# Two-layer transformer trunk with differential attention, latent attention and squared-ReLU MLPs

A Trainium2 kernel in Tile, and a series of changes to it. Each change is traced through the code, then its result is given.

The kernel runs 512 tokens through a differential-attention layer, an MLP, a latent-attention layer and a second MLP, keeping the residual in `res` with features on partitions up to the last down projection. Each fp32 matmul operand is split into a high and a low float32r part, and `mm3` adds three TensorE passes into a PSUM bank. `Weights` streams weight units from DRAM through four raw and three split buffers, while `Filler`, `Later` and `Weave` interleave projection steps, delayed evacuations and attention tasks when the program is traced. Tagged pools hand each tile a slot at its first write, and the framework derives semaphores from the reads and writes of each tile. In the opening `nc.kept` also holds the compute instructions in program order.

## The inputs

The reference program's inputs, by name, type and shape:

~~~text
x: float32 [1, 512, 1024]
attn_norm_g: float32 [2, 1024]
w_qkv_a: float32 [1, 1024, 3072]
lambda_q1: float32 [1, 64]
lambda_k1: float32 [1, 64]
lambda_q2: float32 [1, 64]
lambda_k2: float32 [1, 64]
subln_g: float32 [1, 128]
w_o_a: float32 [1, 1024, 1024]
kv_in_norm_g: float32 [1024]
w_dkv: float32 [1024, 320]
kv_norm_g: float32 [256]
w_ukv: float32 [256, 2048]
w_dq: float32 [1, 1024, 384]
q_norm_g: float32 [1, 384]
w_uq: float32 [1, 384, 1536]
w_o_b: float32 [1, 1024, 1024]
mlp_norm_g: float32 [2, 1024]
w_up: float32 [2, 1024, 4096]
w_down: float32 [2, 4096, 1024]
final_norm_g: float32 [1024]
~~~

## The kernel

This version passes the check below.

~~~python
import math
from contextlib import ExitStack
import numpy as np
import concourse.bass as bass
import concourse.tile as tile
from concourse import mybir
from concourse._compat import with_exitstack
F32 = mybir.dt.float32
F32R = mybir.dt.float32r
AF = mybir.ActivationFunctionType
ALU = mybir.AluOpType
P = 128
T = 512
NT = T // P
D = 1024
KD = D // P
DFF = 4096
NH = 8
HD = 64
EPS = 1e-6
SUBLN_EPS = 1e-5
LAMBDA_INIT = 0.8 - 0.6 * math.exp(-0.3 * 0)
SCALE_A = HD ** -0.5
SCALE_B = (128 + 64) ** -0.5
MASKED = -1e30
G_ATTN_A, G_ATTN_B, G_MLP_A, G_MLP_B, G_KVIN, G_KV, G_Q, G_SUB = 0, 8, 16, 24, 32, 40, 42, 45
G_ROWS = 46
class Engines:
    class Ordered:
        def __init__(self, owner, engine):
            self.owner, self.engine = owner, engine
        def __getattr__(self, name):
            op = getattr(self.engine, name)
            if name == "dma_start" or not self.owner.kept:
                return op
            def call(*args, **kw):
                return self.owner.tc.keep_in_program_order(op(*args, **kw))
            return call
    def __init__(self, tc):
        self.tc, self.kept = tc, False
        self.sync = tc.nc.sync
        self.vector, self.scalar, self.tensor, self.gpsimd = (
            self.Ordered(self, e) for e in (tc.nc.vector, tc.nc.scalar, tc.nc.tensor, tc.nc.gpsimd))
class Weights:
    RAW, DEPTH = 4, 3
    def __init__(self, nc, pool, size):
        self.nc, self.pool, self.size = nc, pool, size
        self.specs, self.raws, self.parts = [], [], []
        self.taken = self.split = 0
        self.eng = nc.vector
    def add(self, name, shape, loads, cols=None, outs=None, eng=None):
        self.specs.append((name, shape, loads, cols, outs, eng or self.eng))
        return len(self.specs) - 1
    def tile(self, dt, name, tag, shape, bufs):
        n = shape[1] * shape[2]
        assert n <= self.size, (name, shape)
        t = self.pool.tile([P, self.size], dt, name=name, tag=tag, bufs=bufs)
        return t[:, :n].rearrange("p (a b) -> p a b", b=shape[2])
    def load(self, upto):
        while len(self.raws) < min(upto, len(self.specs)):
            name, shape, loads, *_ = self.specs[len(self.raws)]
            raw = self.tile(F32, name + "r", "raw", shape, self.RAW)
            for to, src in loads:
                self.nc.sync.dma_start(raw[to], src)
            self.raws.append(raw)
    def prep_h(self, upto):
        while len(self.parts) < min(upto, len(self.specs)):
            n = len(self.parts)
            self.load(n + 1)
            name, shape, _, cols, outs, eng = self.specs[n]
            to = (P, shape[1], cols or shape[2])
            h = self.tile(F32R, name + "h", "wh", to, self.DEPTH)
            l = self.tile(F32R, name + "l", "wl", to, self.DEPTH)
            for d, v in outs or [(lambda t: t, lambda t: t)]:
                self.nc.scalar.copy(d(h), v(self.raws[n]))
            self.parts.append((h, l))
    def prep(self, upto):
        self.prep_h(upto)
        while self.split < min(upto, len(self.specs)):
            n = self.split
            name, shape, _, cols, outs, eng = self.specs[n]
            h, l = self.parts[n]
            for d, v in outs or [(lambda t: t, lambda t: t)]:
                eng.tensor_sub(d(l), v(self.raws[n]), d(h).bitcast(F32))
            self.raws[n] = None
            self.split += 1
            self.load(n + 1 + self.RAW)
    def get(self, n):
        assert n == self.taken, (n, self.taken, self.specs[n][0])
        self.taken += 1
        self.prep(n + 1)
        got, self.parts[n] = self.parts[n], None
        return got
    def ahead(self):
        self.prep(self.taken + 1)
class Filler:
    def __init__(self, jobs):
        self.gen = self.chain(jobs)
        self.left = sum(c for c, _ in jobs)
        self.debt = 0.0
    @staticmethod
    def chain(jobs):
        for _, job in jobs:
            yield from job()
    def pull(self, us):
        self.debt += us
        while self.debt > 0:
            c = next(self.gen, None)
            if c is None:
                self.left = self.debt = 0.0
                return
            self.debt -= c
            self.left -= c
    def drain(self):
        self.pull(1e9)
class Later:
    def __init__(self):
        self.now, self.count, self.due = 0.0, 0, []
    def add(self, us, fn):
        self.count += 1
        self.due.append((self.now + us, self.count, fn))
        self.due.sort(key=lambda d: d[:2])
    def spent(self, us):
        self.now += us
        while self.due and self.due[0][0] <= self.now:
            self.due.pop(0)[2]()
    def flush(self):
        while self.due:
            self.due.pop(0)[2]()
class Weave:
    def __init__(self):
        self.active = []
    def tick(self, share, fill):
        n = max(1, len(self.active))
        for t in list(self.active):
            if next(t, StopIteration) is StopIteration:
                self.active.remove(t)
            else:
                fill.pull(share / n)
        if not self.active:
            fill.pull(share)
    def run(self, tasks, per, fill, settle=0):
        ticks = len(tasks) * per
        n = 0
        while n < ticks or settle and self.active:
            if n % per == 0 and n < ticks:
                self.active.insert(0, tasks[n // per])
            self.tick(fill.left / max(1, ticks + settle - n), fill)
            n += 1
        fill.drain()
def side(jobs, task, every):
    fill = Filler(jobs)
    while next(task, StopIteration) is not StopIteration:
        fill.pull(every)
    fill.drain()
ALL = slice(None)
UNIT = 1152
PASS = 0.000422
SPACE = 0.7
ROPE_US = 6.5
WARM = (9, 8)
PER, LAG_P, LAG_T, LAG_O = 2, 1, 2, 2
LAG_N = (1, 1, 3, 1)
SETTLE_A, SETTLE_B = 8, 4
OP_TAGS = ("acc", "s", "acc", "s", "acc")
@with_exitstack
def trunk(ctx: ExitStack, tc: tile.TileContext, io: dict, out: bass.AP):
    nc = Engines(tc)
    PSUM = bass.MemoryType.PSUM
    const = ctx.enter_context(tc.tile_pool(name="const", bufs=1))
    wp = ctx.enter_context(tc.tile_pool(name="wp", bufs=1))
    ap = ctx.enter_context(tc.tile_pool(name="ap", bufs=1))
    ps = ctx.enter_context(tc.tile_pool(name="ps", bufs=1, space=PSUM))
    NBIG = 46
    BANKS = {"acc": 3, "s": 2, "tr": 2, "o": 1}
    def big(name, dt=F32):
        return ap.tile([P, T], dt, name=name, tag="big", bufs=NBIG)
    def small(name, n=8):
        return ap.tile([P, n], F32, name=name, tag="small", bufs=48)
    def bank(name, tag):
        return ps.tile([P, T], F32, name=name, tag=tag, bufs=BANKS[tag])
    def xs_set(name):
        t = [[ap.tile([P, 4, T], F32R, name=f"{name}{n}{m}", tag="xs", bufs=4) for m in "hl"] for n in range(2)]
        return t, [tuple(t[c // 4][m][:, c % 4, :] for m in range(2)) for c in range(KD)]
    W = Weights(nc, wp, UNIT)
    later = Later()
    def w_view(w, c0, n, k0, nk):
        return w.rearrange("(k p) m -> p k m", p=P)[:, k0:k0 + nk, c0:c0 + n]
    def w_unit(w, c0, n, k0, nk, name, **kw):
        return W.add(name, (P, nk, n), [((ALL,), w_view(w, c0, n, k0, nk))], **kw)
    def w_units(w, c0, n, name, k0=0, nk=KD, step=4):
        return [(w_unit(w, c0, n, k, min(step, k0 + nk - k), f"{name}_{k}"), k - k0, min(step, k0 + nk - k))
                for k in range(k0, k0 + nk, step)]
    def rsqrt_cols(dst, ms, eps, scale=None):
        n = ms.shape[1]
        e = small("rs_e", n)
        if scale is None:
            nc.vector.tensor_scalar_add(e, ms, eps)
        else:
            nc.vector.tensor_scalar(e, ms, scale, eps, op0=ALU.mult, op1=ALU.add)
        nc.gpsimd.tensor_tensor(dst, e, mhalf.to_broadcast([P, n]), op=ALU.pow)
    def transposes(dst, src_of, n=NT):
        for i in range(n):
            nc.tensor.transpose(dst[:, i * P:(i + 1) * P], src_of(i), ident)
    def row_wide(cols, name):
        wide = big(name + "_w")
        nc.vector.tensor_copy(wide.rearrange("p (i q) -> p i q", q=P),
                              cols.unsqueeze(2).to_broadcast([P, NT, P]))
        return wide
    def row_ps(wide, name):
        dst = bank(name + "_ps", "tr")
        transposes(dst, lambda i: wide[:, i * P:(i + 1) * P])
        return dst
    def split_into(h, l, src, scale=None):
        if scale is None:
            nc.scalar.copy(h, src)
            nc.vector.tensor_sub(l, src, h.bitcast(F32))
        else:
            nc.scalar.activation(h, src, AF.Copy, scale=scale)
            nc.vector.scalar_tensor_tensor(l, src, scale, h.bitcast(F32), op0=ALU.mult, op1=ALU.subtract)
    def split(src, name, scale=None):
        h, l = big(name + "h", F32R), big(name + "l", F32R)
        split_into(h, l, src, scale)
        return h, l
    def mm3(dst, a, b, start, stop):
        (ah, al), (bh, bl) = a, b
        nc.tensor.matmul(dst, ah, bh, start=start, stop=False)
        nc.tensor.matmul(dst, ah, bl, start=False, stop=False)
        nc.tensor.matmul(dst, al, bh, start=False, stop=stop)
        us = 3 * PASS * max(256, dst.shape[-1])
        later.spent(us)
        return us
    def sub(pair, *idx):
        return tuple(t[idx] for t in pair)
    def square_sum(src, accum, first):
        if first:
            nc.scalar.activation(accum, src, AF.Square)
        else:
            sq = big("sq")
            nc.scalar.activation(sq, src, AF.Square)
            nc.gpsimd.tensor_add(accum, accum, sq)
    def col_sums(src, dst, name):
        pair = split(src, name)
        yield
        d = bank(name + "ps", "tr")
        for i in range(NT):
            cols = slice(i * P, (i + 1) * P)
            nc.tensor.matmul(d[:, 2 * i:2 * i + 2], pair[0][:, cols], ones, start=True, stop=False)
            nc.tensor.matmul(d[:, 2 * i:2 * i + 2], pair[1][:, cols], ones, start=False, stop=True)
        nc.vector.tensor_copy(dst, d[:, 0:2 * NT:2])
    def project(units, xs, name, done, n_m=2):
        nk = sum(n for _, _, n in units)
        def job():
            dsts = [bank(f"{name}_{m}", "acc") for m in range(n_m)]
            for u, k0, n in units:
                w = W.get(u)
                for m in range(n_m):
                    for k in range(n):
                        yield mm3(dsts[m], sub(w, ALL, k, slice(m * P, (m + 1) * P)), xs[k0 + k],
                                  k0 + k == 0, k0 + k == nk - 1)
                        if m == k == 0:
                            W.ahead()
                    if k0 + n == nk:
                        done(m, dsts[m])
        return nk * n_m * 3 * PASS * T, job
    def values(units, wsel, xs, nk, rcol, got, name):
        def job(ws=None):
            if ws is None:
                ws = [(W.get(u), k0, n) for u, k0, n in units]
            for pr in range(2):
                vh, vl = big(f"{name}vh{pr}", F32R), big(f"{name}vl{pr}", F32R)
                dst = bank(f"{name}vps{pr}", "acc")
                for ii in range(2):
                    tok = slice((2 * pr + ii) * P, (2 * pr + ii + 1) * P)
                    for w, k0, n in ws:
                        for k in range(n):
                            yield mm3(dst[:, ii * 256:(ii + 1) * 256], sub(xs[k0 + k], ALL, tok),
                                      wsel(w, k), k0 + k == 0, k0 + k == nk - 1)
                for ii in range(2):
                    def part(ii=ii, dst=dst, vh=vh, vl=vl, pr=pr):
                        cols = slice(ii * 256, (ii + 1) * 256)
                        split_into(vh[:, cols], vl[:, cols], dst[:, cols], rcol[:, 2 * pr + ii:2 * pr + ii + 1])
                    later.add(ii * SPACE, part)
                got.append((vh, vl))
                W.ahead()
        return nk * NT * 3 * PASS * 256, job
    def v_of(got):
        return lambda hh: lambda j: sub(got[j // 2], ALL, slice((j % 2) * 256 + hh * P, (j % 2) * 256 + (hh + 1) * P))
    def out_proj(w, heads, h0, n, finish, name, tags=("acc",)):
        step = 2
        units = [w_unit(w, m * P, step * P, h0, n, f"{name}w{h0}{m}") for m in range(0, KD, step)]
        def job():
            for at, u in enumerate(units):
                wu = W.get(u)
                for m in range(step):
                    c = step * at + m
                    dst = bank(f"{name}{h0}{c}", tags[c % len(tags)])
                    for k in range(n):
                        yield mm3(dst, sub(wu, ALL, k, slice(m * P, (m + 1) * P)), heads[h0 + k], k == 0, k == n - 1)
                        if m == k == 0:
                            W.ahead()
                    nc.vector.tensor_add(res[:, c, :], dst, res[:, c, :])
                    if finish is not None:
                        finish(c)
        return n * KD * 3 * PASS * T, job
    HALVES = (slice(0, HD), slice(HD, P))
    def stack_q(t, name):
        got = []
        for c in range(2):
            own, other = HALVES[c], HALVES[1 - c]
            s = big(f"{name}s{c}", F32R)
            nc.scalar.copy(s[own, :], t[own, :])
            nc.vector.tensor_sub(s[other, :], t[own, :], s[own, :].bitcast(F32))
            got.append(s)
        return got
    def stack_k(t, name):
        rest = big(f"{name}l", F32R)
        got = []
        for c in range(2):
            own, other = HALVES[c], HALVES[1 - c]
            s = big(f"{name}d{c}", F32R)
            nc.scalar.copy(s[own, :], t[own, :])
            nc.vector.tensor_sub(rest[own, :], t[own, :], s[own, :].bitcast(F32))
            nc.vector.tensor_copy(s[other, :], s[own, :])
            got.append(s)
        return got, rest
    def mm2(dst, q, k, rest, c, tok, n, start):
        own = HALVES[c]
        nc.tensor.matmul(dst, q[:, tok], k[:, :n], start=start, stop=False)
        nc.tensor.matmul(dst, q[own, tok], rest[own, :n], start=False, stop=True)
        later.spent(2 * PASS * max(256, n))
    def rope(src, tabs, got, name, parts=split):
        cosr, sinr = tabs
        t, sw = big(name + "t"), big(name + "sw")
        def swap(b):
            o = (b ^ 1) * 32
            nc.scalar.copy(sw[b * 32:(b + 1) * 32, :], src[o:o + 32, :])
        def turn():
            nc.gpsimd.tensor_mul(sw, sw, sinr)
            nc.gpsimd.tensor_add(t, t, sw)
        for b in range(4):
            later.add(b * SPACE, lambda b=b: swap(b))
        later.add(SPACE, lambda: nc.vector.tensor_mul(t, src, cosr))
        later.add(4 * SPACE, turn)
        later.add(ROPE_US, lambda: got.append(parts(t, name)))
    def tables(rb, name):
        cosr, sinr = big(name + "c"), big(name + "s")
        nc.vector.tensor_mul(cosr, cos0, rb)
        nc.vector.tensor_mul(sinr, sin0, rb)
        return cosr, sinr
    def wait(ticks):
        for _ in range(ticks):
            yield
    def softmax_parts(s, i, scale, total, name):
        n = P * (i + 1)
        st = small(name + "st", 1)
        sm = big(name + "sm")
        nc.vector.tensor_tensor_reduce(
            sm[:, :n], s[:, :n], mask[:, T - n:], -scale, 3e38, ALU.add, ALU.min, st)
        nc.scalar.activation(sm[:, :n], sm[:, :n], AF.Exp, bias=st, scale=-1.0, accum_out=total)
        return sm
    class Head:
        def __init__(self, name, at, quarter, hh):
            self.name, self.at, self.quarter, self.hh = name, at, quarter, hh
            self.o = self.a = None
    def attend(hd, a, i):
        name, gq, ii = hd.name, i // 2, i % 2
        if ii == 0:
            hd.a = [ap.tile([P, 4, 2 * P], F32R, name=f"{name}at{n}{gq}", tag=f"at{n}", bufs=2) for n in "hl"]
        ath, atl = hd.a
        tr = bank(f"{name}tr{i}", "tr")
        transposes(tr, lambda j: a[:, j * P:(j + 1) * P], i + 1)
        cols = (ALL, slice(0, i + 1), slice(ii * P, (ii + 1) * P))
        src = tr[:, :(i + 1) * P].rearrange("p (j q) -> p j q", q=P)
        nc.scalar.copy(ath[cols], src)
        nc.vector.tensor_sub(atl[cols], src, ath[cols].bitcast(F32))
        if ii == 0:
            return
        yield from wait(LAG_O)
        if gq == 0:
            hd.o = bank(name + "o", "o")
        vs = hd.quarter.vs(hd.hh)
        for j in range(i + 1):
            lo = P if j == i else 0
            mm3(hd.o[:, gq * 2 * P + lo:(gq + 1) * 2 * P], vs(j), (ath[:, j, lo:], atl[:, j, lo:]), j == 0, j == i)
    def task_a(hd, i, heads):
        name, n, tok = hd.name, P * (i + 1), slice(i * P, (i + 1) * P)
        q, k = hd.quarter.qs[hd.hh], hd.quarter.ks[hd.hh]
        tot = small(name + "tot", 2)
        got = []
        for c in range(2):
            s = bank(f"{name}s{i}{c}", "s")
            mm2(s[:, :n], q[c], k[0][c], k[1], c, tok, n, True)
            got.append(softmax_parts(s, i, SCALE_A, tot[:, c:c + 1], f"{name}{i}{c}"))
        yield from wait(LAG_P)
        p0, p1 = got
        rc = small(name + "rc", 2)
        nc.vector.reciprocal(rc, tot)
        nc.vector.tensor_scalar(p1[:, :n], p1[:, :n], rc[:, 1:2], nlam, op0=ALU.mult, op1=ALU.mult)
        nc.vector.scalar_tensor_tensor(p0[:, :n], p0[:, :n], rc[:, 0:1], p1[:, :n], op0=ALU.mult, op1=ALU.add)
        yield from wait(LAG_T)
        yield from attend(hd, p0, i)
        if i < NT - 1:
            return
        yield from wait(LAG_N[0])
        osb = big(name + "osb")
        nc.scalar.copy(osb, hd.o)
        yield from wait(LAG_N[1])
        otok = bank(name + "otok", "tr")
        transposes(otok, lambda j: osb[:, j * P:(j + 1) * P])
        ss, r = small(name + "ss", 4), small(name + "r", 4)
        junk = big(name + "junk")
        for j in range(NT):
            cols = slice(j * P, (j + 1) * P)
            nc.scalar.activation(junk[:, cols], otok[:, cols], AF.Square, accum_out=ss[:, j:j + 1])
        rsqrt_cols(r, ss, SUBLN_EPS, 1.0 / P)
        yield from wait(LAG_N[2])
        wide = row_wide(r, name + "rb")
        yield from wait(LAG_N[3])
        rbo = row_ps(wide, name + "rb")
        nc.vector.scalar_tensor_tensor(osb, osb, gsub, rbo, op0=ALU.mult, op1=ALU.mult)
        heads[hd.at] = split(osb, name + "on")
    def task_b(hd, i, heads):
        name, n, tok = hd.name, P * (i + 1), slice(i * P, (i + 1) * P)
        qt = hd.quarter
        s = bank(f"{name}s{i}", "s")
        mm3(s[:, :n], sub(qt.qs[hd.hh], ALL, tok), sub(qt.ks[hd.hh], ALL, slice(0, n)), True, False)
        mm2(s[:, :n], qt.qr[0][hd.hh], *krs[0], hd.hh, tok, n, False)
        tot, rcp = small(name + "tot", 1), small(name + "rc", 1)
        p = softmax_parts(s, i, SCALE_B, tot, f"{name}{i}")
        yield from wait(LAG_P)
        nc.vector.reciprocal(rcp, tot)
        nc.vector.tensor_scalar_mul(p[:, :n], p[:, :n], rcp)
        yield from wait(LAG_T)
        yield from attend(hd, p, i)
        if i == NT - 1:
            yield from wait(LAG_N[0])
            heads[hd.at] = split(hd.o, name + "on")
    w_qkv = io["w_qkv_a"].rearrange("o d m -> (o d) m")
    w_oa = io["w_o_a"].rearrange("o d m -> (o d) m")
    w_dkv, w_ukv = io["w_dkv"], io["w_ukv"]
    w_dq = io["w_dq"].rearrange("o d m -> (o d) m")
    w_uq = io["w_uq"].rearrange("o d m -> (o d) m")
    w_ob = io["w_o_b"].rearrange("o d m -> (o d) m")
    class Quarter:
        def __init__(self):
            self.qs, self.ks, self.v = [], [], []
            self.vs = v_of(self.v)
            self.qr = []
    xs_a, xs_m0, xs_q, xs_kv, xs_m1 = [], [], [], [], []
    rt, heads_a, heads_b = [], [None] * NH, [None] * NH
    r0 = small("r0", 4)
    def qkv_jobs(qt, v_first):
        q = Quarter()
        def v_job():
            return values(w_units(w_qkv, 2 * D + 256 * qt, 256, f"wv{qt}"), lambda w, k: sub(w, ALL, k),
                          xs_a, KD, r0, q.v, f"va{qt}")
        jobs = [v_job()] if v_first else []
        if v_first:
            for u in range(2):
                W.specs[u] = W.specs[u][:-1] + (nc.vector,)
        for at, nm, got, parts in ((0, "q", q.qs, stack_q), (D, "k", q.ks, stack_k)):
            jobs.append(project(w_units(w_qkv, at + 256 * qt, 256, f"w{nm}{qt}"), xs_a, f"{nm}{qt}",
                                lambda m, dst, nm=nm, got=got, parts=parts: rope(dst, rt, got, f"{nm}{qt}{m}", parts)))
        if not v_first:
            jobs.append(v_job())
        return q, jobs
    def split_for(xm, gi, ssq):
        def finish(c):
            split_into(*xm[c], res[:, c, :], g(gi + c))
            square_sum(res[:, c, :], ssq[0], c == 0)
        return finish
    ssq_m0, ssq_b, ssq_m1 = [], [], []
    W.eng = nc.gpsimd
    quarters_a, fill_a = [], []
    q, first_a = qkv_jobs(0, True)
    quarters_a.append(q)
    for qt in range(3):
        q, js = qkv_jobs(qt + 1, False)
        quarters_a.append(q)
        fill_a.append(js)
    fill_a.append([out_proj(w_oa, heads_a, 0, 4, None, "oa")])
    W.eng = nc.vector
    last_a = [out_proj(w_oa, heads_a, 4, 4, split_for(xs_m0, G_MLP_A, ssq_m0), "oa", OP_TAGS)]
    r2b = []
    def hidden(w_up, xs, half, hid, name):
        def done(m, dst):
            a = big(name + "a")
            nc.scalar.activation(a, dst, AF.Relu)
            nc.vector.tensor_mul(a, dst, a)
            hid.append(split(a, name + "h"))
        return [project(w_units(w_up, half * 2048 + mp * 256, 256, f"{name}u{half}{mp}"), xs, f"{name}u{half}{mp}", done)
                for mp in range(8)]
    def down_features(w_dn, hid, half, finish, name):
        def done(mp, m, dst):
            c = 2 * mp + m
            t = big(name + "t")
            nc.vector.tensor_mul(t, dst, r2b[0])
            (nc.gpsimd if half == 0 else nc.vector).tensor_add(res[:, c, :], res[:, c, :], t)
            if finish is not None:
                finish(c)
        return [project(w_units(w_dn, mp * 256, 256, f"{name}d{half}{mp}", k0=16 * half, nk=16), hid, f"{name}d{half}{mp}",
                        lambda m, dst, mp=mp: done(mp, m, dst)) for mp in range(4)]
    def finish_b(c):
        split_into(*xs_q[c], res[:, c, :], g(G_ATTN_B + c))
        xs_kv.append(split(res[:, c, :], f"xkv{c}", g(G_KVIN + c)))
        square_sum(res[:, c, :], ssq_b[0], c == 0)
    hid0 = [[], []]
    up0, down0 = [None, None], [None, None]
    for half in range(2):
        up0[half] = hidden(io["w_up"][0], xs_m0, half, hid0[half], "m0")
        down0[half] = down_features(io["w_down"][0], hid0[half], half, finish_b if half else None, "m0")
    us, cs = [], []
    ssq_u, ssq_c = [], []
    krs, kr_raw, tkq = [], [], {}
    def u_done(m, dst):
        us.append(split(dst, f"u{m}", g(G_Q + m)))
        square_sum(dst, ssq_u[0], m == 0)
    def c_done(m, dst):
        cs.append(split(dst, f"c{m}", g(G_KV + m)))
        square_sum(dst, ssq_c[0], m == 0)
    dq = project(w_units(w_dq, 0, 384, "wdq", step=3), xs_q, "dq", u_done, n_m=3)
    dkv = project(w_units(w_dkv, 0, 256, "wdkv"), xs_kv, "dkv", c_done)
    twice = [(lambda t, b=b: t[:, :, b * HD:(b + 1) * HD], lambda t: t) for b in range(2)]
    kr_u = w_unit(w_dkv, 256, HD, 0, KD, "wkr", cols=P, outs=twice)
    krj = project([(kr_u, 0, KD)], xs_kv, "kr", lambda m, dst: rope(dst, tkq["k"], krs, "kr"), n_m=1)
    def kvq_jobs(qt):
        q = Quarter()
        def pairs(w, k, at):
            return sub(w, ALL, k, slice(at, at + P))
        def heads_mul(kind, units, sel, xin, nk, got, nm):
            def job():
                w = W.get(units)
                for hh in range(2):
                    dst = bank(f"{nm}{qt}{hh}", "acc")
                    for k in range(nk):
                        yield mm3(dst, pairs(w, k, sel(hh)), xin[k], k == 0, k == nk - 1)
                    if hh == 0:
                        W.ahead()
                    t = big(nm + "t")
                    nc.vector.tensor_mul(t, dst, tkq[kind])
                    got.append(split(t, f"{nm}{qt}{hh}"))
                if kind == "rq":
                    dst = bank(f"qr{qt}", "acc")
                    for k in range(nk):
                        yield mm3(dst, pairs(w, k, 2 * P), xin[k], k == 0, k == nk - 1)
                    rope(dst, tkq["q"], q.qr, f"qr{qt}", stack_q)
                else:
                    w4 = tuple(t.rearrange("p k (h m) -> p k h m", h=2) for t in w)
                    _, v = values(None, lambda w, k: sub(w, ALL, k, ALL, slice(P, 2 * P)), xin, nk, tkq["rc"], q.v, f"vb{qt}")
                    yield from v([(w4, 0, nk)])
            return (2 * nk + (nk if kind == "rq" else nk * 2)) * 3 * PASS * T, job
        outs = [
            (lambda t: t[:, :, 0:2 * P].rearrange("p k (h m) -> p k h m", h=2),
             lambda t: t.rearrange("p k (h m) -> p k h m", h=2)[:, :, :, 0:P]),
            (lambda t: t[:, :, 2 * P:3 * P].rearrange("p k (h m) -> p k h m", h=2),
             lambda t: t.rearrange("p k (h m) -> p k h m", h=2)[:, :, :, P:P + HD]),
        ]
        uq = w_unit(w_uq, 384 * qt, 384, 0, 3, f"wuq{qt}", outs=outs)
        ukv = w_unit(w_ukv, 512 * qt, 512, 0, 2, f"wukv{qt}")
        return q, [heads_mul("rq", uq, lambda hh: hh * P, us, 3, q.qs, "qn"),
                   heads_mul("rc_b", ukv, lambda hh: hh * 2 * P, cs, 2, q.ks, "kn")]
    W.eng = nc.gpsimd
    quarters_b, fill_b = [], []
    q, first_b = kvq_jobs(0)
    quarters_b.append(q)
    for qt in range(3):
        q, js = kvq_jobs(qt + 1)
        quarters_b.append(q)
        fill_b.append(js)
    fill_b.append([out_proj(w_ob, heads_b, 0, 4, None, "ob")])
    W.eng = nc.vector
    last_b = [out_proj(w_ob, heads_b, 4, 4, split_for(xs_m1, G_MLP_B, ssq_m1), "ob", OP_TAGS)]
    hid1 = [[], []]
    r2c = small("r2c", 4)
    rtok = []
    fss = const.tile([P, NT, 2], F32, name="fss")
    fr = const.tile([P, NT], F32, name="fr")
    out_d = out.rearrange("o (i p) d -> (o i) p d", p=P)
    def down_tokens(w_dn, hid, half, fc, last):
        units = [(w_unit(w_dn, fc * T, T, 16 * half + k, 2, f"m1d{half}{fc}_{k}"), k) for k in range(0, 16, 2)]
        tags = ("s", "s", "tr", "tr") if (half + fc) % 2 else ("acc", "acc", "acc", "o")
        late = 2 if last else 0
        def job():
            dsts = [bank(f"m1d{half}{fc}{i}", t) for i, t in enumerate(tags)]
            def mul(i, w, k):
                for kk in range(2):
                    yield mm3(dsts[i], sub(hid[k + kk], ALL, slice(i * P, (i + 1) * P)), sub(w, ALL, kk),
                              k + kk == 0, k + kk == 15)
            for u, k in units[:8 - late]:
                w = W.get(u)
                for i in range(NT):
                    yield from mul(i, w, k)
                    if i == 1:
                        W.ahead()
                    if k == 14:
                        token_done(i, dsts[i], half, fc)
            ws = [(W.get(u), k) for u, k in units[8 - late:]]
            for i in range(NT if late else 0):
                for w, k in ws:
                    yield from mul(i, w, k)
                token_done(i, dsts[i], half, fc)
        return 16 * NT * 3 * PASS * T, job
    def token_done(i, dst, half, fc):
        t = rtok[i][fc]
        nc.vector.scalar_tensor_tensor(t, dst, r2c[:, i:i + 1], t, op0=ALU.mult, op1=ALU.add)
        if half == 0:
            return
        junk = big("fjunk")
        nc.scalar.activation(junk, t, AF.Square, accum_out=fss[:, i, fc:fc + 1])
        if fc == 0:
            nc.gpsimd.tensor_mul(t, t, gfin[:, :T])
            return
        s = small("fs", 1)
        f = fr[:, i:i + 1]
        nc.vector.tensor_add(s, fss[:, i, 0:1], fss[:, i, 1:2])
        rsqrt_cols(f, s, EPS, 1.0 / D)
        o0 = rtok[i][0]
        nc.scalar.activation(o0, o0, AF.Copy, scale=f)
        nc.scalar.dma_start(out_d[i][:, :T], o0)
        nc.vector.scalar_tensor_tensor(t, t, f, gfin[:, T:], op0=ALU.mult, op1=ALU.mult)
        nc.sync.dma_start(out_d[i][:, T:], t)
    up1, down1 = [None, None], [None, None]
    for half in range(2):
        up1[half] = hidden(io["w_up"][1], xs_m1, half, hid1[half], "m1")
        down1[half] = [down_tokens(io["w_down"][1], hid1[half], half, fc, half == 1 and fc == 1) for fc in range(2)]
    x_d = io["x"].rearrange("o (i p) d -> (o i) p d", p=P)
    xt = [[big(f"xt{i}{n}") for n in range(2)] for i in range(NT)]
    def load_x(i, eng):
        for n in range(2):
            eng.dma_start(xt[i][n], x_d[i][:, n * T:(n + 1) * T])
    ident = const.tile([P, P], F32, name="ident")
    gcol = const.tile([P, G_ROWS], F32, name="gcol")
    cos0 = const.tile([P, T], F32, name="cos0")
    sin0 = const.tile([P, T], F32, name="sin0")
    mask = const.tile([P, T], F32, name="mask")
    lam4 = const.tile([P, 4, HD], F32, name="lam4")
    gfin = const.tile([P, D], F32, name="gfin")
    def gain_rows(to, *names):
        at = 0
        for name, n in names:
            src = io[name]
            if len(src.shape) == 2:
                src = src.rearrange("l d -> (l d)")
            nc.sync.dma_start(to[at:at + n, :], src.rearrange("(r p) -> r p", p=P))
            at += n
    def gain_cols(rows, n, at):
        gps = bank(f"gps{at}", "o")
        nc.tensor.transpose(gps[:, :n], rows, ident[:n, :n])
        nc.scalar.copy(gcol[:, at:at + n], gps[:, :n])
    def g(i):
        return gcol[:, i:i + 1]
    grow_attn = const.tile([16, P], F32, name="grow_attn")
    grow_rest = const.tile([G_ROWS - 16, P], F32, name="grow_rest")
    load_x(0, nc.sync)
    nc.scalar.dma_start(ident, io["c_ident"])
    gain_rows(grow_attn, ("attn_norm_g", 16))
    W.load(2)
    for i in range(1, NT):
        load_x(i, nc.sync)
    W.load(4)
    gain_rows(grow_rest, ("mlp_norm_g", 16), ("kv_in_norm_g", 8), ("kv_norm_g", 2), ("q_norm_g", 3), ("subln_g", 1))
    nc.sync.dma_start(cos0, io["c_cos"])
    nc.sync.dma_start(sin0, io["c_sin"])
    nc.sync.dma_start(mask, io["c_mask"])
    for n, name in enumerate(("lambda_q1", "lambda_k1", "lambda_q2", "lambda_k2")):
        nc.sync.dma_start(lam4[:, n, :], io[name].broadcast_to([P, HD]))
    nc.sync.dma_start(gfin, io["final_norm_g"].rearrange("(o d) -> o d", o=1).broadcast_to([P, D]))
    mhalf = const.tile([P, 1], F32, name="mhalf")
    nc.kept = True
    nc.vector.memset(mhalf, -0.5)
    ones = const.tile([P, 2], F32R, name="ones")
    nc.vector.memset(ones.bitcast(F32), 1.0)
    idle = big("idle", F32R)
    nc.vector.memset(idle.bitcast(F32), 0.0)
    def keep_warm(n):
        warm = bank("warm", "o")
        for _ in range(n):
            nc.tensor.matmul(warm, idle[:, :P], idle, start=True, stop=True)
    keep_warm(WARM[0])
    lexp = const.tile([P, 2], F32, name="lexp")
    nc.scalar.activation(lexp[:, 0:1], mhalf, AF.Exp)
    if True:
        gain_cols(grow_attn, 16, G_ATTN_A)
    res = const.tile([P, KD, T], F32, name="res")
    xa, pairs_a = xs_set("xa")
    xs_a += pairs_a
    ss0 = small("ss0", 8)
    def turn_x(i):
        tok = slice(i * P, (i + 1) * P)
        trs = [bank(f"xT{i}{n}", "s" if i % 2 else "tr") for n in range(2)]
        for n in range(2):
            transposes(trs[n], lambda c: xt[i][n][:, c * P:(c + 1) * P])
        yield
        tr4 = [t.rearrange("p (c q) -> p c q", q=P) for t in trs]
        x4 = [big(f"x32{i}{n}").rearrange("p (c q) -> p c q", q=P) for n in range(2)]
        for n in range(2):
            gains = gcol[:, G_ATTN_A + 4 * n:G_ATTN_A + 4 * n + 4]
            nc.vector.tensor_mul(x4[n], tr4[n], gains.unsqueeze(2).to_broadcast([P, 4, P]))
        nc.vector.tensor_copy(res[:, 0:4, tok], tr4[0])
        for n in range(2):
            nc.scalar.copy(xa[n][0][:, :, tok], x4[n])
        if i == 0:
            W.prep_h(2)
        nc.scalar.copy(res[:, 4:8, tok], tr4[1])
        for n, eng in enumerate((nc.vector, nc.gpsimd)):
            h, l = xa[n]
            eng.tensor_sub(l[:, :, tok], x4[n], h[:, :, tok].bitcast(F32))
        yield
    def sum_x(i):
        junk = big(f"junk{i}")
        for n in range(2):
            nc.scalar.activation(junk, xt[i][n], AF.Square, accum_out=ss0[:, 2 * i + n:2 * i + n + 1])
        if i % 2:
            ms = small("ms0", 2)
            nc.vector.tensor_add(ms, ss0[:, 2 * i - 2:2 * i + 2:2], ss0[:, 2 * i - 1:2 * i + 2:2])
            rsqrt_cols(r0[:, i - 1:i + 1], ms, EPS, 1.0 / D)
    fill = Filler(first_a)
    v_tile = first_a[0][0] / NT
    turns = [turn_x(i) for i in range(NT)]
    for i in (0, 0, 1, 2):
        next(turns[i])
    keep_warm(WARM[1])
    W.prep(2)
    next(turns[1])
    fill.pull(v_tile)
    next(turns[3])
    next(turns[2])
    sum_x(0)
    sum_x(1)
    fill.pull(v_tile)
    next(turns[3])
    sum_x(2)
    sum_x(3)
    fill.pull(v_tile)
    gain_cols(grow_rest, G_ROWS - 16, 16)
    wide = row_wide(r0, "rb0")
    lprod = const.tile([P, 2, HD], F32, name="lprod")
    lsum = const.tile([P, 2], F32, name="lsum")
    nc.vector.tensor_mul(lprod, lam4[:, 0::2, :], lam4[:, 1::2, :])
    nc.vector.reduce_sum(lsum, lprod, axis=mybir.AxisListType.X)
    nc.scalar.activation(lexp, lsum, AF.Exp)
    nlam = const.tile([P, 1], F32, name="nlam")
    nc.vector.tensor_sub(nlam, lexp[:, 1:2], lexp[:, 0:1])
    nc.vector.tensor_scalar_add(nlam, nlam, -LAMBDA_INIT)
    gsub = const.tile([P, 1], F32, name="gsub")
    nc.vector.tensor_scalar_mul(gsub, g(G_SUB), 1.0 - LAMBDA_INIT)
    fill.pull(v_tile)
    nc.kept = False
    rt += tables(row_ps(wide, "rb0"), "ta")
    fill.drain()
    weave = Weave()
    for qt in range(4):
        tasks = [task_a(hd, i, heads_a)
                 for hd in (Head(f"a{qt}{hh}", 2 * qt + hh, quarters_a[qt], hh) for hh in range(2)) for i in range(NT)]
        fill = Filler(fill_a[qt])
        if qt == 0:
            fill.pull(5.0)
        later.flush()
        weave.run(tasks, PER, fill, SETTLE_A if qt == 3 else 0)
    _, pairs_m = xs_set("xm")
    xs_m0 += pairs_m
    ssq_m0.append(big("ssq_m0"))
    Filler(last_a).drain()
    def mlp_scale(ssq, r2, name):
        ssc, r = small(name + "ssc", 4), small(name + "r", 4)
        yield from col_sums(ssq, ssc, name + "cs")
        rsqrt_cols(r, ssc, EPS, 1.0 / D)
        nc.vector.tensor_mul(r2, r, r)
        yield
    def scale0():
        yield
        r2 = small("m0r2", 4)
        yield from mlp_scale(ssq_m0[0], r2, "m0")
        w = row_wide(r2, "m0rb")
        yield
        t = big("m0r2b")
        nc.scalar.copy(t, row_ps(w, "m0rb"))
        r2b.append(t)
    side(up0[0], scale0(), 10.0)
    Filler(down0[0] + up0[1]).drain()
    _, pairs_q = xs_set("xq")
    xs_q += pairs_q
    ssq_b.append(big("ssq_b"))
    Filler(down0[1]).drain()
    rB, r2B = small("rB", 4), small("r2B", 4)
    ssq_u.append(big("ssq_u"))
    ssq_c.append(big("ssq_c"))
    def scale_b():
        s = small("bssc", 4)
        yield from col_sums(ssq_b[0], s, "csb")
        rsqrt_cols(rB, s, EPS, 1.0 / D)
        nc.vector.tensor_mul(r2B, rB, rB)
        w = row_wide(rB, "rbB")
        yield
        tkq["k"] = tables(row_ps(w, "rbB"), "tk")
    def latent_scale(ssq, n, name):
        s, r = small(name + "s", 4), small(name + "r", 4)
        yield from col_sums(ssq, s, name + "cs")
        nc.vector.tensor_mul(s, s, r2B)
        rsqrt_cols(r, s, EPS, 1.0 / n)
        nc.vector.tensor_mul(r, r, rB)
        w = row_wide(r, name + "rb")
        yield
        t = big(name + "rbs")
        nc.scalar.copy(t, row_ps(w, name + "rb"))
        return r, t
    def scale_u():
        _, tkq["rq"] = yield from latent_scale(ssq_u[0], 384, "lq")
        yield
        tkq["q"] = tables(tkq["rq"], "tq")
    def scale_c():
        tkq["rc"], tkq["rc_b"] = yield from latent_scale(ssq_c[0], 256, "lc")
    def stages(gen, *at):
        for us in at:
            later.add(us, lambda: next(gen, None))
    stages(scale_b(), 5.0, 8.5, 12.0)
    stages(scale_u(), 20.5, 23.5, 27.0, 28.5)
    stages(scale_c(), 28.0, 31.0, 34.5)
    Filler([dq, dkv, krj] + first_b).drain()
    for qt in range(4):
        tasks = [task_b(hd, i, heads_b)
                 for hd in (Head(f"b{qt}{hh}", 2 * qt + hh, quarters_b[qt], hh) for hh in range(2)) for i in range(NT)]
        fill = Filler(fill_b[qt])
        if qt == 0:
            fill.pull(3.0)
        later.flush()
        weave.run(tasks, PER, fill, SETTLE_B if qt == 3 else 0)
    _, pairs_m = xs_set("xn")
    xs_m1 += pairs_m
    ssq_m1.append(big("ssq_m1"))
    Filler(last_b).drain()
    def scale1():
        yield
        yield from mlp_scale(ssq_m1[0], r2c, "m1")
        for i in range(NT):
            rtok.append([big(f"rt{i}{n}") for n in range(2)])
            for n in range(2):
                tr = bank(f"rT{i}{n}", "tr")
                transposes(tr, lambda c: res[:, 4 * n + c, i * P:(i + 1) * P])
                nc.scalar.copy(rtok[i][n], tr)
                yield
    side(up1[0], scale1(), 4.0)
    Filler(down1[0] + up1[1] + down1[1]).drain()
_INS = [
    "x", "attn_norm_g", "w_qkv_a", "lambda_q1", "lambda_k1", "lambda_q2", "lambda_k2", "subln_g", "w_o_a",
    "kv_in_norm_g", "w_dkv", "kv_norm_g", "w_ukv", "w_dq", "q_norm_g", "w_uq", "w_o_b",
    "mlp_norm_g", "w_up", "w_down", "final_norm_g",
]
def _constants():
    f = np.float32
    pos = np.arange(T, dtype=f)
    inv = (f(10000.0) ** (-np.arange(0, HD, 2, dtype=f) / f(HD))).astype(f)
    ang = (pos[:, None] * inv[None, :]).astype(f)
    cos, sin = np.cos(ang).astype(f).T, np.sin(ang).astype(f).T
    mask = np.zeros((P, T), f)
    mask[:, T - P:] = np.where(np.arange(P)[None, :] <= np.arange(P)[:, None], f(0), f(MASKED))
    return {
        "c_ident": np.eye(P, dtype=f),
        "c_cos": np.ascontiguousarray(np.concatenate([cos] * 4)),
        "c_sin": np.ascontiguousarray(np.concatenate([-sin, sin] * 2)),
        "c_mask": mask,
    }
def kernel(**inputs):
    import concourse.bacc as bacc
    from concourse.bass_utils import run_bass_kernel_spmd
    nc = bacc.Bacc("TRN2", target_bir_lowering=False, num_devices=1, dynamic_dma_scratch_size=1024)
    arrays, io = {}, {}
    given = {n: np.ascontiguousarray(inputs[n]) for n in _INS}
    given.update(_constants())
    for name, a in given.items():
        arrays[f"in_{name}"] = a
        io[name] = nc.dram_tensor(f"in_{name}", a.shape, mybir.dt.from_np(a.dtype), kind="ExternalInput").ap()
    out = nc.dram_tensor("out", (1, T, D), F32, kind="ExternalOutput").ap()
    with tile.TileContext(nc) as tc:
        trunk(tc, io, out)
    r = run_bass_kernel_spmd(nc, [arrays], core_ids=[0])
    return r.results[0]["out"]
~~~

## The check

Each version is built for the chip and then run in the instruction-level simulator with its race detector on. The run must end, and the outputs must be finite and agree with the reference within bounds. A version can fail by a data race (a PSUM bank conflict among them), a semaphore race, a deadlock, NaN or inf, wrong values, a read of memory that it has not written, or a refusal by the build. The simulator fills memory that was never written with NaN and refuses most reads of bytes that still belong to an earlier tile. Tile gives a tile its slot at its first write; tiles of one tag take their slots in the order in which the code first writes them, while other ready work may be reordered; a deadlock over slots is found when the kernel is built.

## Change 1, to the kernel above

~~~diff
--- before.py
+++ after.py
@@ -46,7 +46,7 @@
     def __init__(self, nc, pool, size):
         self.nc, self.pool, self.size = nc, pool, size
         self.specs, self.raws, self.parts = [], [], []
-        self.taken = self.split = 0
+        self.taken = 0
         self.eng = nc.vector
     def add(self, name, shape, loads, cols=None, outs=None, eng=None):
         self.specs.append((name, shape, loads, cols, outs, eng or self.eng))
@@ -63,7 +63,7 @@
             for to, src in loads:
                 self.nc.sync.dma_start(raw[to], src)
             self.raws.append(raw)
-    def prep_h(self, upto):
+    def prep(self, upto):
         while len(self.parts) < min(upto, len(self.specs)):
             n = len(self.parts)
             self.load(n + 1)
@@ -71,19 +71,12 @@
             to = (P, shape[1], cols or shape[2])
             h = self.tile(F32R, name + "h", "wh", to, self.DEPTH)
             l = self.tile(F32R, name + "l", "wl", to, self.DEPTH)
+            raw = self.raws[n]
             for d, v in outs or [(lambda t: t, lambda t: t)]:
-                self.nc.scalar.copy(d(h), v(self.raws[n]))
+                self.nc.scalar.copy(d(h), v(raw))
+                eng.tensor_sub(d(l), v(raw), d(h).bitcast(F32))
             self.parts.append((h, l))
-    def prep(self, upto):
-        self.prep_h(upto)
-        while self.split < min(upto, len(self.specs)):
-            n = self.split
-            name, shape, _, cols, outs, eng = self.specs[n]
-            h, l = self.parts[n]
-            for d, v in outs or [(lambda t: t, lambda t: t)]:
-                eng.tensor_sub(d(l), v(self.raws[n]), d(h).bitcast(F32))
             self.raws[n] = None
-            self.split += 1
             self.load(n + 1 + self.RAW)
     def get(self, n):
         assert n == self.taken, (n, self.taken, self.specs[n][0])
@@ -158,7 +151,7 @@
 PASS = 0.000422
 SPACE = 0.7
 ROPE_US = 6.5
-WARM = (9, 8)
+WARM = 9
 PER, LAG_P, LAG_T, LAG_O = 2, 1, 2, 2
 LAG_N = (1, 1, 3, 1)
 SETTLE_A, SETTLE_B = 8, 4
@@ -282,7 +275,7 @@
                         split_into(vh[:, cols], vl[:, cols], dst[:, cols], rcol[:, 2 * pr + ii:2 * pr + ii + 1])
                     later.add(ii * SPACE, part)
                 got.append((vh, vl))
-                W.ahead()
+            W.ahead()
         return nk * NT * 3 * PASS * 256, job
     def v_of(got):
         return lambda hh: lambda j: sub(got[j // 2], ALL, slice((j % 2) * 256 + hh * P, (j % 2) * 256 + (hh + 1) * P))
@@ -456,9 +449,6 @@
             return values(w_units(w_qkv, 2 * D + 256 * qt, 256, f"wv{qt}"), lambda w, k: sub(w, ALL, k),
                           xs_a, KD, r0, q.v, f"va{qt}")
         jobs = [v_job()] if v_first else []
-        if v_first:
-            for u in range(2):
-                W.specs[u] = W.specs[u][:-1] + (nc.vector,)
         for at, nm, got, parts in ((0, "q", q.qs, stack_q), (D, "k", q.ks, stack_k)):
             jobs.append(project(w_units(w_qkv, at + 256 * qt, 256, f"w{nm}{qt}"), xs_a, f"{nm}{qt}",
                                 lambda m, dst, nm=nm, got=got, parts=parts: rope(dst, rt, got, f"{nm}{qt}{m}", parts)))
@@ -673,11 +663,9 @@
     nc.vector.memset(ones.bitcast(F32), 1.0)
     idle = big("idle", F32R)
     nc.vector.memset(idle.bitcast(F32), 0.0)
-    def keep_warm(n):
-        warm = bank("warm", "o")
-        for _ in range(n):
-            nc.tensor.matmul(warm, idle[:, :P], idle, start=True, stop=True)
-    keep_warm(WARM[0])
+    warm = bank("warm", "s")
+    for _ in range(WARM):
+        nc.tensor.matmul(warm, idle[:, :P], idle, start=True, stop=True)
     lexp = const.tile([P, 2], F32, name="lexp")
     nc.scalar.activation(lexp[:, 0:1], mhalf, AF.Exp)
     if True:
@@ -688,7 +676,7 @@
     ss0 = small("ss0", 8)
     def turn_x(i):
         tok = slice(i * P, (i + 1) * P)
-        trs = [bank(f"xT{i}{n}", "s" if i % 2 else "tr") for n in range(2)]
+        trs = [bank(f"xT{i}{n}", "tr") for n in range(2)]
         for n in range(2):
             transposes(trs[n], lambda c: xt[i][n][:, c * P:(c + 1) * P])
         yield
@@ -700,8 +688,6 @@
         nc.vector.tensor_copy(res[:, 0:4, tok], tr4[0])
         for n in range(2):
             nc.scalar.copy(xa[n][0][:, :, tok], x4[n])
-        if i == 0:
-            W.prep_h(2)
         nc.scalar.copy(res[:, 4:8, tok], tr4[1])
         for n, eng in enumerate((nc.vector, nc.gpsimd)):
             h, l = xa[n]
@@ -718,21 +704,19 @@
     fill = Filler(first_a)
     v_tile = first_a[0][0] / NT
     turns = [turn_x(i) for i in range(NT)]
-    for i in (0, 0, 1, 2):
-        next(turns[i])
-    keep_warm(WARM[1])
+    next(turns[0])
+    next(turns[0])
+    next(turns[1])
     W.prep(2)
     next(turns[1])
+    for i in range(NT - 2):
+        sum_x(i)
+        fill.pull(v_tile)
+        next(turns[i + 2])
+        next(turns[i + 2])
+    sum_x(2)
     fill.pull(v_tile)
-    next(turns[3])
-    next(turns[2])
-    sum_x(0)
-    sum_x(1)
-    fill.pull(v_tile)
-    next(turns[3])
-    sum_x(2)
     sum_x(3)
-    fill.pull(v_tile)
     gain_cols(grow_rest, G_ROWS - 16, 16)
     wide = row_wide(r0, "rb0")
     lprod = const.tile([P, 2, HD], F32, name="lprod")
~~~

This merges `prep_h` into `prep`, moves `W.ahead()` to the end of `values`, cuts the warm-up to one run on an `s` bank, and reorders the `turn_x`, `sum_x` and `fill.pull` calls. Two things are to be checked: whether each `turn_x` finds both `tr` banks released by work earlier in program order, and whether every `xa` token slice and `r0` column is written before the pulled `values` work reads it.

`BANKS` gives `tr` two slots. The first step of `turn_x` fills both, `xT{i}0` and `xT{i}1`. The second step reads them in two `tensor_mul` calls and then in the copies into `res[:, 0:4, tok]` and `res[:, 4:8, tok]`. Turns 0 to 3 run one after another, and only `W.prep(2)`, which touches SBUF tags, stands between the steps of turn 1. `warm` uses `s`, `gain_cols` uses `o`, `values` uses `acc`. Both last reads therefore precede the next turn's transposes.

A `values` step costs c = `3 * PASS * 256`, and `v_tile` is 8c. Eight rounded subtractions leave `debt` at 6·2**-54, so three pulls end after 9, 17 and 25 steps, reaching tokens 1, 2 and 3. Turns 0 and 1 end before the first pull, turn 2 before the second, turn 3 before the third. Step 17 fires the first `part`, which reads `r0[:, 0:1]`; `sum_x(1)` has written columns 0 and 1 just before that pull. `values` needs columns 2 and 3 only from the fourth pull on, and `row_wide(r0, "rb0")` reads them before it; both stand after `sum_x(3)`. Every read has an earlier writer.

Verdict: it passes the check.

Result: the version passed the check.

## Change 2, on top of change 1

~~~diff
--- before.py
+++ after.py
@@ -151,7 +151,7 @@
 PASS = 0.000422
 SPACE = 0.7
 ROPE_US = 6.5
-WARM = 9
+WARM = 14
 PER, LAG_P, LAG_T, LAG_O = 2, 1, 2, 2
 LAG_N = (1, 1, 3, 1)
 SETTLE_A, SETTLE_B = 8, 4
@@ -449,6 +449,9 @@
             return values(w_units(w_qkv, 2 * D + 256 * qt, 256, f"wv{qt}"), lambda w, k: sub(w, ALL, k),
                           xs_a, KD, r0, q.v, f"va{qt}")
         jobs = [v_job()] if v_first else []
+        if v_first:
+            for u in range(2):
+                W.specs[u] = W.specs[u][:-1] + (nc.gpsimd if u == 1 else nc.vector,)
         for at, nm, got, parts in ((0, "q", q.qs, stack_q), (D, "k", q.ks, stack_k)):
             jobs.append(project(w_units(w_qkv, at + 256 * qt, 256, f"w{nm}{qt}"), xs_a, f"{nm}{qt}",
                                 lambda m, dst, nm=nm, got=got, parts=parts: rope(dst, rt, got, f"{nm}{qt}{m}", parts)))
@@ -676,23 +679,20 @@
     ss0 = small("ss0", 8)
     def turn_x(i):
         tok = slice(i * P, (i + 1) * P)
-        trs = [bank(f"xT{i}{n}", "tr") for n in range(2)]
         for n in range(2):
-            transposes(trs[n], lambda c: xt[i][n][:, c * P:(c + 1) * P])
-        yield
-        tr4 = [t.rearrange("p (c q) -> p c q", q=P) for t in trs]
-        x4 = [big(f"x32{i}{n}").rearrange("p (c q) -> p c q", q=P) for n in range(2)]
-        for n in range(2):
-            gains = gcol[:, G_ATTN_A + 4 * n:G_ATTN_A + 4 * n + 4]
-            nc.vector.tensor_mul(x4[n], tr4[n], gains.unsqueeze(2).to_broadcast([P, 4, P]))
-        nc.vector.tensor_copy(res[:, 0:4, tok], tr4[0])
-        for n in range(2):
-            nc.scalar.copy(xa[n][0][:, :, tok], x4[n])
-        nc.scalar.copy(res[:, 4:8, tok], tr4[1])
-        for n, eng in enumerate((nc.vector, nc.gpsimd)):
+            tr = bank(f"xT{i}{n}", "tr")
+            transposes(tr, lambda c: xt[i][n][:, c * P:(c + 1) * P])
+            tr4 = tr.rearrange("p (c q) -> p c q", q=P)
+            x32 = big(f"x32{i}{n}")
+            x4 = x32.rearrange("p (c q) -> p c q", q=P)
+            nc.vector.tensor_mul(x4, tr4, gcol[:, G_ATTN_A + 4 * n:G_ATTN_A + 4 * n + 4].unsqueeze(2).to_broadcast([P, 4, P]))
+            if n:
+                nc.scalar.copy(res[:, 4 * n:4 * n + 4, tok], tr4)
+            else:
+                nc.vector.tensor_copy(res[:, 4 * n:4 * n + 4, tok], tr4)
             h, l = xa[n]
-            eng.tensor_sub(l[:, :, tok], x4[n], h[:, :, tok].bitcast(F32))
-        yield
+            nc.scalar.copy(h[:, :, tok], x4)
+            (nc.gpsimd if n else nc.vector).tensor_sub(l[:, :, tok], x4, h[:, :, tok].bitcast(F32))
     def sum_x(i):
         junk = big(f"junk{i}")
         for n in range(2):
@@ -703,21 +703,20 @@
             rsqrt_cols(r0[:, i - 1:i + 1], ms, EPS, 1.0 / D)
     fill = Filler(first_a)
     v_tile = first_a[0][0] / NT
-    turns = [turn_x(i) for i in range(NT)]
-    next(turns[0])
-    next(turns[0])
-    next(turns[1])
+    turn_x(0)
     W.prep(2)
-    next(turns[1])
-    for i in range(NT - 2):
-        sum_x(i)
-        fill.pull(v_tile)
-        next(turns[i + 2])
-        next(turns[i + 2])
-    sum_x(2)
-    fill.pull(v_tile)
-    sum_x(3)
-    gain_cols(grow_rest, G_ROWS - 16, 16)
+    for i in range(1, NT):
+        turn_x(i)
+        sum_x(i - 1)
+        if i < NT - 1:
+            fill.pull(v_tile)
+    sum_x(NT - 1)
+    nc.scalar.dma_start(cos0, io["c_cos"])
+    nc.scalar.dma_start(sin0, io["c_sin"])
+    nc.scalar.dma_start(mask, io["c_mask"])
+    for n, name in enumerate(("lambda_q1", "lambda_k1", "lambda_q2", "lambda_k2")):
+        nc.scalar.dma_start(lam4[:, n, :], io[name].broadcast_to([P, HD]))
+    nc.scalar.dma_start(gfin, io["final_norm_g"].rearrange("(o d) -> o d", o=1).broadcast_to([P, D]))
     wide = row_wide(r0, "rb0")
     lprod = const.tile([P, 2, HD], F32, name="lprod")
     lsum = const.tile([P, 2], F32, name="lsum")
~~~

This makes `turn_x` a plain function with one `tr` bank per half, lengthens the warm-up, reorders the opening, and replaces the `gain_cols(grow_rest, ...)` call with constant loads on the scalar queue. Two things are to be checked: whether the `gcol` columns from 16 on are written before `g(G_SUB)` and later gains read them, and whether the repeated loads into `cos0`, `mask` and `lam4` are ordered with their readers.

`gcol` has 46 columns, and its only writer is `nc.scalar.copy(gcol[:, at:at + n], gps[:, :n])` in `gain_cols`. The call that remains, `gain_cols(grow_attn, 16, G_ATTN_A)`, fills columns 0 to 15. `turn_x` reads columns 0 to 7, so it is served. The diff drops the call that filled 30 columns from 16 on: `grow_rest` is still loaded but never transposed, and columns 16 to 45 have no writer.

`G_SUB` is 45. The first reader is `nc.vector.tensor_scalar_mul(gsub, g(G_SUB), 1.0 - LAMBDA_INIT)`, ahead of every MLP and latent gain. With no writer there is nothing to wait for, and it reads unwritten bytes.

The repeated loads bring the same DRAM data into `cos0`, `sin0`, `mask`, `lam4` and `gfin`. `lprod`, `tables` and the later readers stand below both loads, and the framework makes them wait for both. The Trainium skill's "DMA: Bandwidth & Descriptors" states that the full semaphore count means the data has landed. That place holds, but the `gsub` line fails.

Verdict: it reads memory that it has not written, or goes out of bounds.

Result: the version read memory that it had not written, or went out of bounds.

~~~text
RuntimeError: Attempt to read data for sbuf tensor gcol_80 (id: 19) accessed memory that's uninitialized
~~~

## Change 3, to the kernel above

~~~diff
--- before.py
+++ after.py
@@ -158,7 +158,8 @@
 PASS = 0.000422
 SPACE = 0.7
 ROPE_US = 6.5
-WARM = (9, 8)
+FIRST_A, FIRST_B = 8.0, 3.0
+WARM = (5, 8)
 PER, LAG_P, LAG_T, LAG_O = 2, 1, 2, 2
 LAG_N = (1, 1, 3, 1)
 SETTLE_A, SETTLE_B = 8, 4
@@ -652,9 +653,9 @@
         return gcol[:, i:i + 1]
     grow_attn = const.tile([16, P], F32, name="grow_attn")
     grow_rest = const.tile([G_ROWS - 16, P], F32, name="grow_rest")
-    load_x(0, nc.sync)
     nc.scalar.dma_start(ident, io["c_ident"])
     gain_rows(grow_attn, ("attn_norm_g", 16))
+    load_x(0, nc.sync)
     W.load(2)
     for i in range(1, NT):
         load_x(i, nc.sync)
@@ -755,7 +756,7 @@
                  for hd in (Head(f"a{qt}{hh}", 2 * qt + hh, quarters_a[qt], hh) for hh in range(2)) for i in range(NT)]
         fill = Filler(fill_a[qt])
         if qt == 0:
-            fill.pull(5.0)
+            fill.pull(FIRST_A)
         later.flush()
         weave.run(tasks, PER, fill, SETTLE_A if qt == 3 else 0)
     _, pairs_m = xs_set("xm")
@@ -823,7 +824,7 @@
                  for hd in (Head(f"b{qt}{hh}", 2 * qt + hh, quarters_b[qt], hh) for hh in range(2)) for i in range(NT)]
         fill = Filler(fill_b[qt])
         if qt == 0:
-            fill.pull(3.0)
+            fill.pull(FIRST_B)
         later.flush()
         weave.run(tasks, PER, fill, SETTLE_B if qt == 3 else 0)
     _, pairs_m = xs_set("xn")
~~~

This shortens the first warm-up to five matmuls, issues the `ident` and `grow_attn` loads before `load_x(0, nc.sync)`, and raises the first attention pull from 5.0 to `FIRST_A`, 8.0. Two things are to be checked: whether `rope` work reached by the longer pull leaves `acc` banks and `qs` entries correctly ordered around `later.flush()`, and whether the reordered loads still precede every reader of `xt`, `ident` and `grow_attn`.

`fill_a[0]` opens with the `q1` projection, whose steps cost `3 * PASS * 512`, about 0.648, so a pull of 8.0 takes 13. Step 12 ends `m == 0`; resuming calls `done`, and `rope` queues its work. Step 13 fires only `swap(0)`, and `later.flush()` runs the rest by due time: multiply and swaps, `turn`, then `got.append`. Head 1's `done` comes after step 16, in the weave, so `qs` fills in order.

`acc` has three banks. The last swap of `k0_0` is due 2.1 after its `done`, within the four steps, 2.59, of `k0_1`. The swaps of `k0_1` end in step 4 of the pull. `q1_0` takes the third bank, and `q1_1` is first written in step 5, with both `k0` banks already read.

`ident`, `grow_attn` and `xt[0]` are loaded into separate buffers, and their first readers, `gain_cols` and the transposes of `turn_x`, stand below all the loads. The framework makes each reader wait for its load's completion, whatever the issue order. The five warm-up matmuls read only `idle` and write an `o` bank without readers, which `gain_cols` takes next.

Verdict: it passes the check.

Result: the version passed the check.
